# A change to a kernel

A Trainium2 kernel in Tile for eight cores. Each change is traced through the code before it is run; then its result is given, and at the end why.

## The inputs

From the reference program:

~~~python
D_MODEL = 1024
BATCH = 1
SEQ = 2048
DEPTH = 2
N_A_LAYERS = DEPTH // 2
N_B_LAYERS = DEPTH - N_A_LAYERS
CHUNK = 128
A_EXPAND = 2
A_WIDTH = A_EXPAND * D_MODEL
A_GROUPS = 16
A_GROUP_DIM = A_WIDTH // A_GROUPS
HEAD_DIM = 64
N_Q_HEADS = D_MODEL // HEAD_DIM
N_KV_HEADS = max(1, N_Q_HEADS // 8)
Q_PER_KV = N_Q_HEADS // N_KV_HEADS
B_WIDTH = N_Q_HEADS * HEAD_DIM
KV_WIDTH = N_KV_HEADS * HEAD_DIM
WINDOW = 128
ROPE_THETA = 10000.0
EPS = 1e-5
kernel_name = "yoco_gmlp_swa_sink_hybrid"
_drawn_inputs = setup_float32
def setup_float32(seed: int = 0) -> dict:
    key = jax.random.key(0)
    ks = jax.random.split(key, 20)
    f32 = jnp.float32
    nrm = lambda k, shp, sc: jax.random.normal(k, shp, f32) * sc
    return {
        "x": nrm(ks[0], (BATCH, SEQ, D_MODEL), 1.0),
        "a_norm_g": 1.0 + nrm(ks[1], (N_A_LAYERS, D_MODEL), 0.02),
        "a_w_in": nrm(ks[2], (N_A_LAYERS, D_MODEL, 3 * A_WIDTH), D_MODEL ** -0.5),
        "a_ln_g": 1.0 + nrm(ks[3], (N_A_LAYERS, A_WIDTH), 0.02),
        "a_ln_b": nrm(ks[4], (N_A_LAYERS, A_WIDTH), 0.02),
        "a_ws": nrm(ks[5], (N_A_LAYERS, A_GROUPS, CHUNK, CHUNK), 0.5 * CHUNK ** -0.5),
        "a_bs": 1.0 + nrm(ks[6], (N_A_LAYERS, A_GROUPS, CHUNK), 0.02),
        "a_w_out": nrm(ks[7], (N_A_LAYERS, A_WIDTH, D_MODEL), 0.5 * A_WIDTH ** -0.5),
        "kv_norm_g": 1.0 + nrm(ks[8], (D_MODEL,), 0.02),
        "w_kv": nrm(ks[9], (D_MODEL, 2 * KV_WIDTH), D_MODEL ** -0.5),
        "b_kv": nrm(ks[10], (2 * KV_WIDTH,), 0.02),
        "b_norm_g": 1.0 + nrm(ks[11], (N_B_LAYERS, D_MODEL), 0.02),
        "b_w_in": nrm(ks[12], (N_B_LAYERS, D_MODEL, 2 * B_WIDTH), D_MODEL ** -0.5),
        "b_bq": nrm(ks[13], (N_B_LAYERS, B_WIDTH), 0.02),
        "b_sinks": nrm(ks[14], (N_B_LAYERS, N_Q_HEADS), 1.0),
        "b_w_out": nrm(ks[15], (N_B_LAYERS, B_WIDTH, D_MODEL), B_WIDTH ** -0.5),
        "final_norm_g": 1.0 + nrm(ks[16], (D_MODEL,), 0.02),
    }
def setup_float32(seed=0):
    import zlib
    import numpy as np
    out = dict(_drawn_inputs(seed))
    spreads = {}
    factors = {'a_norm_g': 5.861,
     'a_ln_g': 8.0,
     'a_ln_b': 8.0,
     'a_bs': 8.0,
     'kv_norm_g': 8.0,
     'b_kv': 4.956,
     'b_norm_g': 8.0,
     'b_bq': 8.0,
     'b_sinks': 64.0,
     'final_norm_g': 8.179}
    for name, (base, spread) in spreads.items():
        noise = np.random.default_rng([zlib.crc32(name.encode()), seed]).standard_normal(out[name].shape)
        drawn = base * np.exp(spread * noise) if base else spread * noise
        out[name] = __import__('jax').numpy.asarray(drawn.astype(out[name].dtype))
    for name, factor in factors.items():
        out[name] = (out[name] * factor).astype(out[name].dtype)
    return out
def setup_inputs():
    return {k: jnp.asarray(v).astype(jnp.bfloat16) for k, v in setup_float32(0).items()}
~~~

## The kernel

This version passes the check below.

~~~python
import ml_dtypes
import numpy as np
from concourse import bass, mybir
from concourse.libnrt import PhysicalAddress, get_dma_mask_from_physical, logical_to_physical_core_id
BF = mybir.dt.bfloat16
F32 = mybir.dt.float32
ALU = mybir.AluOpType
ACT = mybir.ActivationFunctionType
AX = mybir.AxisListType
EPS = 1e-5
NEG = -1.0e30
def input_shard_spec():
    return {"x": (None, ("core_a", "core_b", "hbm"), None)}
def _tables():
    pos = np.arange(2048, dtype=np.float32)
    inv = (np.float32(10000.0) ** (-np.arange(0, 64, 2, dtype=np.float32) / np.float32(64))).astype(np.float32)
    ang = (pos[:, None] * inv[None, :]).astype(np.float32)
    cos, sin = np.cos(ang), np.sin(ang)
    t = np.concatenate([cos, cos, -sin, sin], axis=1).astype(np.float32)
    t = t.reshape(8, 2, 128, 128).transpose(0, 2, 1, 3).reshape(8, 128, 256)
    neg = np.zeros((8, 128, 1), np.float32)
    neg[0] = NEG / 64
    return np.ascontiguousarray(np.concatenate([t, neg], axis=2))
def _masks():
    p, f = np.arange(128)[:, None], np.arange(128)[None, :]
    mc, mp, ml = (f >= p), (f < p), (f <= p)
    m = np.concatenate([np.tile(mc, (1, 4)), np.tile(mp, (1, 4)), ml], axis=1)
    return np.ascontiguousarray(m.astype(ml_dtypes.bfloat16))
def kernel(tc, ins, outs):
    with tc.manual_schedule(engines={mybir.EngineType.PE, mybir.EngineType.Activation, mybir.EngineType.DVE}):
        _kernel(tc, ins, outs)
def _kernel(tc, ins, outs):
    nc = tc.nc
    out = outs[0]
    table = nc.inline_tensor(_tables(), name="rope_table")
    eye_t = nc.inline_tensor(np.eye(128, dtype=ml_dtypes.bfloat16), name="eye_table")
    mask_t = nc.inline_tensor(_masks(), name="mask_table")
    with tc.tile_pool(name="const", bufs=1) as cp, tc.tile_pool(name="work", bufs=2) as wk, \
            tc.tile_pool(name="wts", bufs=13) as wp, \
            tc.tile_pool(name="ps", bufs=1, space=bass.MemoryType.PSUM) as pp:
        def bank(i, shape, dt=F32):
            return pp.tile(shape, dt, tag=f"b{i}", name=f"ps{i}")
        ident = cp.tile([128, 128], BF, name="ident")
        nc.scalar.dma_start(ident[:], eye_t[:, :])
        gla = cp.tile([8, 128], BF, name="gla")
        x = cp.tile([128, 2, 1024], BF, name="x")
        nc.sync.dma_start(x[:, 0, :], ins["x"][0, 0:128, :])
        nc.sync.dma_start(gla[:], ins["a_norm_g"][0].rearrange("(k p) -> k p", p=128))
        nc.sync.dma_start(x[:, 1, :], ins["x"][0, 128:256, :])
        wv = ins["a_w_in"][0].rearrange("(k p) n -> p k n", p=128)
        def wload(view, k0, n0):
            t = wp.tile([128, 4, 512], BF, tag="w", name="w")
            nc.sync.dma_start(t[:], view[:, k0:k0 + 4, n0:n0 + 512])
            return t
        def wload_rows(view, f0):
            t = wp.tile([128, 2, 1024], BF, tag="w", name="wr")
            nc.sync.dma_start(t[:], view[:, f0:f0 + 2, :])
            return t
        Wv = []
        for nb in range(4):
            Wv.append([wload(wv, k0, 2048 + nb * 512) for k0 in (0, 4)])
            if nb == 1:
                ws = cp.tile([128, 16, 128], BF, name="ws", tag="T4a")
                nc.sync.dma_start(ws[:], ins["a_ws"][0].rearrange("g t s -> t g s"))
                bs_b = cp.tile([128, 2048], BF, name="bs_b", tag="T4c")
                nc.sync.dma_start(bs_b[:], ins["a_bs"][0].flatten().partition_broadcast(128))
        Wu, Wg = [], []
        for nb in range(4):
            Wg.append([wload(wv, k0, 4096 + nb * 512) for k0 in (0, 4)])
            Wu.append([wload(wv, k0, nb * 512) for k0 in (0, 4)])
        wov = ins["a_w_out"][0].rearrange("(k p) n -> p k n", p=128)
        Wo = [wload_rows(wov, f) for f in range(0, 16, 2)]
        wkv = cp.tile([128, 8, 256], BF, name="wkv")
        nc.sync.dma_start(wkv[:], ins["w_kv"][:].rearrange("(k p) n -> p k n", p=128))
        fg = cp.tile([128, 1024], BF, name="fg")
        nc.sync.dma_start(fg[:], ins["final_norm_g"][:].partition_broadcast(128))
        wbv = ins["b_w_in"][0].rearrange("(k p) n -> p k n", p=128)
        Wbq = [[wload(wbv, k0, nb * 512) for k0 in (0, 4)] for nb in range(2)]
        Wbg = [[wload(wbv, k0, 1024 + nb * 512) for k0 in (0, 4)] for nb in range(2)]
        wbo = ins["b_w_out"][0].rearrange("(k p) n -> p k n", p=128)
        Wbo = [wload_rows(wbo, f) for f in range(0, 8, 2)]
        masks = cp.tile([128, 1152], BF, name="masks")
        mc4 = masks[:, 0:512].rearrange("p (j f) -> p j f", j=4)
        mp4 = masks[:, 512:1024].rearrange("p (j f) -> p j f", j=4)
        mc = masks[:, 0:128]
        gl = cp.tile([48, 128], BF, name="gl")
        nc.gpsimd.dma_start(gl[16:32, :], ins["a_ln_g"][0].rearrange("(k p) -> k p", p=128))
        nc.gpsimd.dma_start(gl[32:48, :], ins["a_ln_b"][0].rearrange("(k p) -> k p", p=128))
        nc.gpsimd.dma_start(gl[0:8, :], ins["b_norm_g"][0].rearrange("(k p) -> k p", p=128))
        nc.gpsimd.dma_start(gl[8:16, :], ins["kv_norm_g"][:].rearrange("(k p) -> k p", p=128))
        nc.gpsimd.dma_start(masks[:], mask_t[:, :])
        bqr = cp.tile([1, 1024], BF, name="bqr")
        nc.gpsimd.dma_start(bqr[:], ins["b_bq"][:])
        bkvr = cp.tile([1, 256], BF, name="bkvr")
        nc.gpsimd.dma_start(bkvr[:], ins["b_kv"][:].rearrange("(o n) -> o n", o=1))
        sk = cp.tile([128, 16], BF, name="sk")
        nc.gpsimd.dma_start(sk[:], ins["b_sinks"][0].partition_broadcast(128))
        tab = cp.tile([128, 257], F32, name="tab")
        pid = nc.gpsimd.partition_id()
        nc.gpsimd.dma_start(tab[:], table[bass.ds(pid, 1), :, :].rearrange("o p n -> (o p) n"))
        mhalf = cp.tile([128, 1], F32, name="mhalf")
        nc.vector.memset(mhalf[:], -0.5)
        ones = cp.tile([128, 512], BF, name="ones")
        nc.vector.memset(ones[:], 1.0)
        ones_f = cp.tile([128, 128], F32, name="ones_f")
        nc.vector.memset(ones_f[:], 1.0)
        warm = bank(7, [128, 512])
        silu_table = cp.tile([128, 1], F32, name="silu_table")
        nc.scalar.activation(silu_table[:], mhalf[:], ACT.Silu)
        for _ in range(5):
            nc.tensor.matmul(warm[:], ones[:, 0:128], ones[:], start=True, stop=True)
        def pow_rs(dst, src, scale):
            t = wk.tile([128, 1], F32, tag="pw", name="pw")
            nc.vector.tensor_scalar(t[:], src, scale, EPS, ALU.mult, ALU.add)
            nc.gpsimd.tensor_tensor(dst, t[:], mhalf[:], ALU.pow)
        ga_ps = bank(6, [128, 8], BF)
        nc.tensor.transpose(ga_ps[:], gla[:], ident[0:8, 0:8])
        ag = cp.tile([128, 8], F32, name="ag")
        nc.vector.tensor_copy(ag[:], ga_ps[:])
        ident_f = cp.tile([128, 128], F32, name="ident_f")
        xT = cp.tile([128, 8, 256], BF, name="xT", tag="T4d")
        rx = cp.tile([128, 2], F32, name="rx")
        ssx = [wk.tile([128, 1], F32, tag="ss", name="ss") for c in range(2)]
        for c in range(2):
            junk = wk.tile([128, 1024], BF, tag="junk", name="junk", bufs=1)
            nc.scalar.activation(junk[:], x[:, c, :], ACT.Square, accum_out=ssx[c][:])
            for hh in range(2):
                tp = bank(c * 2 + hh, [128, 4, 128], BF)
                for k in range(4):
                    kk = hh * 4 + k
                    nc.tensor.transpose(tp[:, k, :], x[:, c, kk * 128:(kk + 1) * 128], ident[:])
                nc.vector.tensor_tensor(xT[:, hh * 4:hh * 4 + 4, c * 128:(c + 1) * 128], tp[:], ag[:, hh * 4:hh * 4 + 4].unsqueeze(2).to_broadcast([128, 4, 128]), ALU.mult)
        vraw_ = cp.tile([128, 2, 2048], F32, name="vraw", tag="T16")
        vraw = [vraw_[:, c, :] for c in range(2)]
        vst = [cp.tile([128, 4, 6], F32, name=f"vst{c}") for c in range(2)]
        vh_ = cp.tile([128, 2, 2048], BF, name="vh", tag="T8b")
        vh = [vh_[:, c, :] for c in range(2)]
        wsT = cp.tile([128, 16, 128], BF, name="wsT", tag="T4b")
        Cc = cp.tile([128, 16, 128], F32, name="Cc", tag="T8a")
        rx2 = cp.tile([128, 2], F32, name="rx2")
        rb = cp.tile([128, 256], F32, name="rb")
        gt = cp.tile([128, 48], F32, name="gt")
        gt32 = cp.tile([128, 16], F32, name="gt32")
        def vblock(nb):
            pss = [bank(4 + c if nb == 0 else nb * 2 % 4 + c, [128, 512]) for c in range(2)]
            for kh in ((0, 8),) if nb else ((0, 4), (4, 8)):
                for c in range(2):
                    for k in range(*kh):
                        nc.tensor.matmul(pss[c][:], xT[:, k, c * 128:(c + 1) * 128], Wv[nb][k // 4][:, k % 4, :], start=(k == 0), stop=(k == 7))
            for c in range(2):
                nc.scalar.copy(vraw[c][:, nb * 512:(nb + 1) * 512], pss[c][:])
                nc.vector.bn_stats(vst[c][:, nb, :], pss[c][:])
        vblock(0)
        for c in range(2):
            pow_rs(rx[:, c:c + 1], ssx[c][:], 1.0 / 1024)
        nc.vector.tensor_copy(ident_f[:], ident[:])
        nc.vector.tensor_tensor(rx2[:], rx[:], rx[:], ALU.mult)
        dgs = []
        for c in range(2):
            dg = wk.tile([128, 128], F32, tag="dg", name="dg")
            nc.vector.tensor_scalar(dg[:], ident_f[:], rx[:, c:c + 1], None, ALU.mult)
            dgs.append(dg)
        vblock(1)
        rb_ps = bank(7, [128, 256])
        for c in range(2):
            nc.tensor.matmul(rb_ps[:, c * 128:(c + 1) * 128], ones_f[:], dgs[c][:], start=True, stop=True)
        nc.scalar.copy(rb[:], rb_ps[:])
        gt_ps = bank(6, [128, 48], BF)
        nc.tensor.transpose(gt_ps[:], gl[:], ident[0:48, 0:48])
        nc.vector.tensor_copy(gt[:], gt_ps[:])
        lng, lnb = gt[:, 16:32], gt[:, 32:48]
        nc.vector.tensor_scalar(gt32[:], gt[:, 0:16], 32.0, None, ALU.mult)
        bg, kvg = gt32[:, 0:8], gt32[:, 8:16]
        for h in range(2):
            tp = bank(4 + h, [128, 8, 128], BF)
            for g in range(8):
                nc.tensor.transpose(tp[:, g, :], ws[:, h * 8 + g, :], ident[:])
            nc.vector.tensor_tensor(wsT[:, h * 8:h * 8 + 8, :], tp[:], mc.unsqueeze(1).to_broadcast([128, 8, 128]), ALU.mult)
        vblock(2)
        rss = {}
        for q in range(4):
            rss[q] = bank(4 + q, [128, 4, 128])
            nc.tensor.matmul(rss[q][:].rearrange("p a b -> p (a b)"), ones[:, 0:128], wsT[:, q * 4:q * 4 + 4, :].rearrange("p a b -> p (a b)"), start=True, stop=True)
        def make_cc(q):
            for g in range(4):
                gi = q * 4 + g
                nc.vector.scalar_tensor_tensor(Cc[:, gi, :], rss[q][:, g, :], lnb[:, gi:gi + 1], bs_b[:, gi * 128:(gi + 1) * 128], ALU.mult, ALU.add)
        for q in range(3):
            make_cc(q)
        vblock(3)
        mv = cp.tile([128, 2, 2], F32, name="mv")
        for c in range(2):
            nc.vector.bn_aggr(mv[:, c, :], vst[c][:].rearrange("p a b -> p (a b)"))
        sv_ = cp.tile([128, 2], F32, name="sv_")
        nc.vector.tensor_tensor(sv_[:], mv[:, :, 1], rx2[:], ALU.mult)
        nc.vector.tensor_scalar(sv_[:], sv_[:], EPS, None, ALU.add)
        rv = cp.tile([128, 2], F32, name="rv")
        nc.gpsimd.tensor_tensor(rv[:], sv_[:], mhalf[:].to_broadcast([128, 2]), ALU.pow)
        sc_ = cp.tile([128, 2], F32, name="sc_")
        nm = cp.tile([128, 1], F32, name="nm")
        def make_vh():
            nc.vector.tensor_tensor(sc_[:], rv[:], rx[:], ALU.mult)
            nc.vector.tensor_scalar(nm[:], mv[:, 1, 0:1], sc_[:, 1:2], -1.0, ALU.mult, ALU.mult)
            nc.vector.tensor_scalar(vh[0][:], vraw[0][:], mv[:, 0, 0:1], sc_[:, 0:1], ALU.subtract, ALU.mult)
            nc.scalar.activation(vh[1][:], vraw[1][:], ACT.Identity, bias=nm[:], scale=sc_[:, 1:2])
        yT = cp.tile([128, 16, 256], BF, name="yT", tag="T8c")
        uss = {}
        LAG = 3
        for i in range(16 + LAG):
            if i < 16:
                nb, co = i // 4, (i % 4) * 128
                ps_u, ps_g = bank(i % 2, [128, 256]), bank(2 + i % 2, [128, 256])
                for k in range(8):
                    nc.tensor.matmul(ps_g[:], Wg[nb][k // 4][:, k % 4, co:co + 128], xT[:, k, :], start=(k == 0), stop=(k == 7))
                for k in range(8):
                    nc.tensor.matmul(ps_u[:], Wu[nb][k // 4][:, k % 4, co:co + 128], xT[:, k, :], start=(k == 0), stop=(k == 7))
                gs = wk.tile([128, 256], F32, tag="gs", name="gs")
                nc.vector.tensor_tensor(gs[:], ps_g[:], rb[:], ALU.mult)
                sl = wk.tile([128, 256], F32, tag="sl", name="sl")
                nc.scalar.activation(sl[:], gs[:], ACT.Silu)
                us = wk.tile([128, 256], F32, tag="us", name="us", bufs=4)
                nc.vector.tensor_tensor(us[:], ps_u[:], sl[:], ALU.mult)
                uss[i] = us
                if i == 0:
                    make_vh()
                if i == 1:
                    make_cc(3)
            m = i - LAG
            if m >= 0:
                ps_s = bank(4 + (m + 2) % 4 if m < 14 else 4 + m % 2, [128, 256])
                for c in range(2):
                    nc.tensor.matmul(ps_s[:, c * 128:(c + 1) * 128], vh[c][:, m * 128:(m + 1) * 128], wsT[:, m, :], start=True, stop=True)
                s2 = wk.tile([128, 2, 128], F32, tag="s2", name="s2")
                nc.vector.scalar_tensor_tensor(s2[:], ps_s[:].rearrange("p (c t) -> p c t", c=2), lng[:, m:m + 1], Cc[:, m, :].unsqueeze(1).to_broadcast([128, 2, 128]), ALU.mult, ALU.add)
                s3 = wk.tile([128, 256], F32, tag="s3", name="s3", bufs=2)
                nc.gpsimd.tensor_tensor(s3[:], uss[m][:], rb[:], ALU.mult)
                nc.vector.tensor_tensor(yT[:, m, :], s2[:].rearrange("p c t -> p (c t)"), s3[:], ALU.mult)
        mli = cp.tile([128, 4, 128], mybir.dt.int32, name="mli")
        nc.vector.tensor_copy(mli[:], masks[:, 1024:1152].unsqueeze(1).to_broadcast([128, 4, 128]))
        skn = cp.tile([128, 16], F32, name="skn")
        for n in range(2):
            for hf in range(2):
                nc.vector.tensor_scalar(skn[:, n * 8 + hf * 4:n * 8 + hf * 4 + 4], sk[:, n * 8:n * 8 + 8].rearrange("p (j h) -> p h j", h=2)[:, hf, :], -1.0, None, ALU.mult)
        negr = cp.tile([128, 128], BF, name="negr")
        nc.vector.tensor_scalar(negr[:], ones[:, 0:128], tab[:, 256:257], None, ALU.mult)
        fg32 = cp.tile([128, 1024], F32, name="fg32", tag="T4e")
        nc.gpsimd.tensor_scalar(fg32[:], fg[:], 32.0, None, ALU.mult)
        hres = [cp.tile([128, 1024], F32, name=f"hres{c}") for c in range(2)]
        hsp = cp.tile([128, 4, 1024], BF, name="hsp", tag="T8b")
        hhi, hlo = [hsp[:, c, :] for c in range(2)], [hsp[:, 2 + c, :] for c in range(2)]
        hTk_ = cp.tile([128, 2, 8, 128], BF, name="hTk", tag="T4a")
        hTb_ = cp.tile([128, 2, 8, 128], BF, name="hTb", tag="T4b")
        hTk, hTb = [hTk_[:, c] for c in range(2)], [hTb_[:, c] for c in range(2)]
        def rnorm32(dst, pss, base, hr, after_first=None):
            s_ = [wk.tile([128, 1], F32, tag=f"ss{n}", name="ss") for n in range(2)]
            for n in range(2):
                sl_ = slice(n * 512, n * 512 + 512)
                nc.vector.tensor_tensor(hr[:, sl_], pss[n][:], base[:, sl_], ALU.add)
                junk = wk.tile([128, 512], BF, tag="junk2", name="junk2")
                nc.scalar.activation(junk[:], hr[:, sl_], ACT.Square, accum_out=s_[n][:])
                if n == 0 and after_first is not None:
                    after_first()
            t = wk.tile([128, 1], F32, tag="pw", name="pw")
            nc.vector.tensor_scalar(t[:], s_[0][:], s_[1][:], 1024 * EPS, ALU.add, ALU.add)
            nc.gpsimd.tensor_tensor(dst, t[:], mhalf[:], ALU.pow)
        def wa_mm(c, pss, f0, f1):
            for f in range(f0, f1):
                for n in range(2):
                    nc.tensor.matmul(pss[n][:], yT[:, f, c * 128:(c + 1) * 128], Wo[f // 2][:, f % 2, n * 512:(n + 1) * 512], start=(f == 0), stop=(f == 15))
        rhs_ = {}
        def hchain_a(c, pss):
            rhs_[c] = wk.tile([128, 1], F32, tag="rh", name="r")
            rnorm32(rhs_[c][:], pss, x[:, c, :], hres[c])
        def hchain_b(c):
            r = rhs_[c]
            for n in range(2):
                sl_ = slice(n * 512, n * 512 + 512)
                nc.scalar.activation(hhi[c][:, sl_], hres[c][:, sl_], ACT.Copy, scale=r[:])
                nc.vector.scalar_tensor_tensor(hlo[c][:, sl_], hres[c][:, sl_], r[:], hhi[c][:, sl_], ALU.mult, ALU.subtract)
        def transpose_h(c, k_first):
            for q in range(2):
                tp = bank(q, [128, 4, 128])
                for k in range(4):
                    kk = (q * 4 + k) * 128
                    nc.tensor.matmul(tp[:, k, :], hhi[c][:, kk:kk + 128], ident[:], start=True, stop=False)
                    nc.tensor.matmul(tp[:, k, :], hlo[c][:, kk:kk + 128], ident[:], start=False, stop=True)
                sl_ = slice(q * 4, q * 4 + 4)
                for which in ("kb" if k_first else "bk"):
                    if which == "b":
                        nc.vector.tensor_tensor(hTb[c][:, sl_, :], tp[:], bg[:, sl_].unsqueeze(2).to_broadcast([128, 4, 128]), ALU.mult)
                    else:
                        for k in range(4):
                            nc.scalar.activation(hTk[c][:, q * 4 + k, :], tp[:, k, :], ACT.Copy, scale=kvg[:, q * 4 + k:q * 4 + k + 1])
        kvb = [cp.tile([128, 384], BF, name=f"kvb{i}") for i in range(3)]
        def rope(dst_a, dst_b, ps, n, c):
            cosb = tab[:, c * 128:c * 128 + 64].unsqueeze(1).to_broadcast([128, n, 64])
            p3 = ps.rearrange("p (h d) -> p h d", d=64)
            b3 = dst_b.rearrange("p (h d) -> p h d", d=64)
            nc.vector.tensor_tensor(dst_a.rearrange("p (h d) -> p h d", d=64), p3, cosb, ALU.mult)
            for hf in range(2):
                s_ = tab[:, c * 128 + 64 + hf * 32:c * 128 + 96 + hf * 32].unsqueeze(1).to_broadcast([128, n, 32])
                nc.vector.tensor_tensor(b3[:, :, hf * 32:hf * 32 + 32], p3[:, :, (1 - hf) * 32:(2 - hf) * 32], s_, ALU.mult)
        krs = {}
        def kv_mm(c):
            ps = bank(2, [128, 256])
            for k in range(8):
                nc.tensor.matmul(ps[:], hTk[c][:, k, :], wkv[:, k, :], start=(k == 0), stop=False)
            nc.tensor.matmul(ps[:], ones[0:1, 0:128], bkvr[:], start=False, stop=True)
            nc.scalar.copy(kvb[1 + c][:, 256:384], ps[:, 128:256])
            krs[c] = ps
        def k_rope(c):
            ps = krs[c]
            ra = wk.tile([128, 128], F32, tag="ka", name="ra")
            rb_ = wk.tile([128, 128], F32, tag="kb", name="rb_")
            rope(ra[:], rb_[:], ps[:, 0:128], 2, c)
            kr = wk.tile([128, 2, 2, 64], BF, tag="kr", name="kr")
            for d in range(2):
                nc.vector.tensor_tensor(kr[:, :, d, :], ra[:].rearrange("p (h d) -> p h d", d=64), rb_[:].rearrange("p (h d) -> p h d", d=64), ALU.add)
            krs[c] = kr
        def k_tr(c):
            tp = bank(3, [128, 2, 128], BF)
            for h in range(2):
                nc.tensor.transpose(tp[:, h, :], krs[c][:, h, :, :].rearrange("p a b -> p (a b)"), ident[:])
            nc.scalar.copy(kvb[1 + c][:, 0:256], tp[:].rearrange("p a b -> p (a b)"))
        sg_ = cp.tile([128, 2, 1024], F32, name="sg", tag="T8a")
        sg = [sg_[:, c] for c in range(2)]
        def gate(c, n):
            ps = bank(6 + n, [128, 512])
            for k in range(8):
                nc.tensor.matmul(ps[:], hTb[c][:, k, :], Wbg[n][k // 4][:, k % 4, :], start=(k == 0), stop=(k == 7))
            nc.scalar.activation(sg[c][:, n * 512:(n + 1) * 512], ps[:], ACT.Silu)
        qT_ = cp.tile([128, 4, 4, 128], BF, name="qT", tag="T4c")
        qT = [[qT_[:, 2 * c + n] for n in range(2)] for c in range(2)]
        qrs = {}
        def q_mm(c, n):
            ps = bank(6 + n, [128, 512])
            for k in range(8):
                nc.tensor.matmul(ps[:], hTb[c][:, k, :], Wbq[n][k // 4][:, k % 4, :], start=(k == 0), stop=False)
            nc.tensor.matmul(ps[:], ones[0:1, 0:128], bqr[:, n * 512:(n + 1) * 512], start=False, stop=True)
            qrs[c, n] = ps
        def q_rope(c, n):
            ps = qrs[c, n]
            a = wk.tile([128, 512], F32, tag="qa", name="qa")
            b = wk.tile([128, 512], F32, tag="qb", name="qb")
            rope(a[:], b[:], ps[:], 8, c)
            qr = wk.tile([128, 512], BF, tag="qr", name="qr")
            nc.gpsimd.tensor_tensor(qr[:], a[:], b[:], ALU.add)
            qrs[c, n] = qr
        def q_tr(c, n, bk):
            tp = bank(bk, [128, 4, 128], BF)
            for j in range(4):
                nc.tensor.transpose(tp[:, j, :], qrs[c, n][:, j * 128:(j + 1) * 128], ident[:])
            nc.scalar.copy(qT[c][n][:], tp[:])
        yy = cp.tile([128, 4, 1024], BF, name="yy", tag="T8c")
        yB = [yy[:, c] for c in range(2)]
        units = [(c, n, hf) for c in (1, 0) for n in range(2) for hf in range(2)]
        st = {}
        def hs(t, n, hf):
            return t[:, n * 512:(n + 1) * 512].rearrange("p (j h d) -> p h j d", h=2, d=64)[:, hf, :, :]
        def scores(u):
            c, n, hf = units[u]
            prev, cur = kvb[c], kvb[c + 1]
            rows = slice(hf * 64, hf * 64 + 64)
            b0 = u % 2 * 2
            pps, cps = bank(b0, [128, 4, 128]), bank(b0 + 1, [128, 4, 128])
            for j in range(4):
                if c == 0:
                    nc.tensor.matmul(pps[:, j, :], ones[rows, 0:128], negr[rows, 0:128], start=True, stop=False)
                nc.tensor.matmul(pps[:, j, :], qT[c][n][rows, j, :], prev[rows, n * 128:(n + 1) * 128], start=(c != 0), stop=True)
            for j in range(4):
                nc.tensor.matmul(cps[:, j, :], qT[c][n][rows, j, :], cur[rows, n * 128:(n + 1) * 128], start=True, stop=True)
            st[u] = dict(pps=pps, cps=cps)
        def select(u):
            s = st[u]
            nc.vector.copy_predicated(s["pps"][:].rearrange("p a b -> p (a b)"), mli[:].rearrange("p a b -> p (a b)"), s["cps"][:].rearrange("p a b -> p (a b)"))
        def rowmax(u):
            s = st[u]
            s["mx"] = wk.tile([128, 4], F32, tag="mx", name="mx")
            nc.vector.reduce_max(s["mx"][:], s["pps"][:], AX.X)
        def negmax(u):
            c, n, hf = units[u]
            s = st[u]
            s0 = n * 8 + hf * 4
            nb = wk.tile([128, 4], F32, tag="nb", name="nb")
            nc.vector.scalar_tensor_tensor(nb[:], s["mx"][:], -0.125, skn[:, s0:s0 + 4], ALU.mult, ALU.min)
            es = wk.tile([128, 4], F32, tag="es", name="es")
            nc.gpsimd.tensor_tensor(es[:], nb[:], skn[:, s0:s0 + 4], ALU.subtract)
            s["nb"], s["es"] = nb, es
        def exps(u):
            c, n, hf = units[u]
            s = st[u]
            P = wk.tile([128, 4, 128], BF, tag="P", name="P")
            dn = wk.tile([128, 4], F32, tag="dn", name="dn")
            for j in range(4):
                nc.scalar.activation(P[:, j, :], s["pps"][:, j, :], ACT.Exp, bias=s["nb"][:, j:j + 1], scale=0.125, accum_out=dn[:, j:j + 1])
            nc.scalar.activation(s["es"][:], s["es"][:], ACT.Exp)
            den = wk.tile([128, 4], F32, tag="den", name="den")
            nc.gpsimd.tensor_tensor(den[:], dn[:], s["es"][:], ALU.add)
            s["P"], s["den"] = P, den
        def p_tr(u):
            c, n, hf = units[u]
            s = st[u]
            tp = bank(4, [128, 4, 128], BF)
            for j in range(4):
                nc.tensor.transpose(tp[:, j, :], s["P"][:, j, :], ident[:])
            pr = wk.tile([128, 4, 128], BF, tag="pr", name="pr")
            nc.scalar.copy(pr[:], tp[:])
            s["pr"] = pr
        def recip(u):
            c, n, hf = units[u]
            s = st[u]
            den = s["den"]
            nc.vector.reciprocal(den[:], den[:])
            sd = wk.tile([128, 4, 64], F32, tag="sd", name="sd")
            nc.gpsimd.tensor_tensor(sd[:], hs(sg[c], n, hf), den[:].unsqueeze(2).to_broadcast([128, 4, 64]), ALU.mult)
            s["sd"] = sd
        def pmask(u):
            s = st[u]
            pr = s["pr"]
            pTc = wk.tile([128, 4, 128], BF, tag="pTc", name="pTc")
            pTp = wk.tile([128, 4, 128], BF, tag="pTp", name="pTp")
            nc.vector.tensor_tensor(pTc[:], pr[:], mc4, ALU.mult)
            nc.vector.tensor_tensor(pTp[:], pr[:], mp4, ALU.mult)
            s["pTc"], s["pTp"] = pTc, pTp
        def pv(u):
            c, n, hf = units[u]
            s = st[u]
            vp = kvb[c][:, 256 + n * 64:256 + n * 64 + 64]
            vc = kvb[c + 1][:, 256 + n * 64:256 + n * 64 + 64]
            o = bank(5, [128, 4, 64])
            for j in range(4):
                nc.tensor.matmul(o[:, j, :], s["pTp"][:, j, :], vp, start=True, stop=False)
                nc.tensor.matmul(o[:, j, :], s["pTc"][:, j, :], vc, start=False, stop=True)
            s["o"] = o
        def y_out(u):
            c, n, hf = units[u]
            s = st[u]
            nc.vector.tensor_tensor(hs(yB[c], n, hf), s["o"][:], s["sd"][:], ALU.mult)
        yBT = [yy[:, 2 + c].rearrange("p (k r) -> p k r", k=8) for c in range(2)]
        fo_ = cp.tile([128, 2, 1024], BF, name="fo", tag="T4d")
        fo = [fo_[:, c] for c in range(2)]
        def y_tr(c, n):
            tp = bank(4, [128, 4, 128], BF)
            for k in range(4):
                kk = (n * 4 + k) * 128
                nc.tensor.transpose(tp[:, k, :], yB[c][:, kk:kk + 128], ident[:])
            nc.scalar.copy(yBT[c][:, n * 4:n * 4 + 4, :], tp[:])
        def wb_mm(c, n, ps, k0, k1):
            for k in range(k0, k1):
                nc.tensor.matmul(ps[:], yBT[c][:, k, :], Wbo[k // 2][:, k % 2, n * 512:(n + 1) * 512], start=(k == 0), stop=(k == 7))
        fin = {}
        def final_a(c, pss):
            h2 = wk.tile([128, 1024], F32, tag="h2", name="h2", bufs=1)
            r = wk.tile([128, 1], F32, tag="rh", name="r")
            h2g = wk.tile([128, 512], F32, tag="h2g", name="h2g", bufs=1)
            rnorm32(r[:], pss, hres[c], h2, lambda: nc.gpsimd.tensor_tensor(h2g[:], h2[:, 0:512], fg32[:, 0:512], ALU.mult))
            fin[c] = h2, r, h2g
        def final_b(c):
            h2, r, h2g = fin[c]
            nc.scalar.activation(fo[c][:, 0:512], h2g[:], ACT.Copy, scale=r[:])
            nc.vector.scalar_tensor_tensor(fo[c][:, 512:1024], h2[:, 512:1024], r[:], fg32[:, 512:1024], ALU.mult, ALU.mult)
        gath = [cp.tile([128, 8, 1024], BF, name=f"gath{c}", tag=["T16", "gath1"][c]) for c in range(2)]
        with tc.collective(replica_groups=[list(range(8))], shared_outs=[kvb[0][:], gath[0][:], gath[1][:]], sems=4) as cc:
            def send_halo():
                for arm in tc.SwitchCoreId([mybir.EngineType.Pool], n=512):
                    rank = arm.logical % 8
                    nxt = logical_to_physical_core_id(arm.logical - rank + (rank + 1) % 8, arm.node_id_4)
                    pa = PhysicalAddress.from_phys(nxt, node_id=arm.node_id_4)
                    mask = get_dma_mask_from_physical(arm.pa.phys, nxt)
                    cc.remote_dma(kvb[0][:], kvb[2][:], remote_sem=cc.sems[0], pid=pa.pnc, routing_id=pa.rid, dma_engine_mask=mask)
                    prv = logical_to_physical_core_id(arm.logical - rank + (rank + 7) % 8, arm.node_id_4)
                    cc.wait_inc(cc.sems[0], bin(get_dma_mask_from_physical(prv, arm.pa.phys)).count("1"), acquire=[kvb[0][:]])
            def store(c, parts):
                for arm in tc.SwitchCoreId([mybir.EngineType.Pool, mybir.EngineType.SP], n=512):
                    rank = arm.logical % 8
                    dstc = logical_to_physical_core_id(arm.logical - rank, arm.node_id_4)
                    if rank == 0:
                        nc.sync.dma_start(out[0, c * 128:(c + 1) * 128, :], fo[c][:])
                        tot = 0
                        for r in range(1, 8):
                            sp = logical_to_physical_core_id(arm.logical + r, arm.node_id_4)
                            tot += bin(get_dma_mask_from_physical(sp, dstc)).count("1")
                        dv = out[0].rearrange("(r c p) n -> c p r n", r=8, c=2)[c]
                        for s, n0, n1 in parts:
                            cc.wait_inc(cc.sems[s], tot, acquire=[gath[c][:, :, n0:n1]])
                            nc.sync.dma_start(dv[:, 1:8, n0:n1], gath[c][:, 1:8, n0:n1])
                    else:
                        pa = PhysicalAddress.from_phys(dstc, node_id=arm.node_id_4)
                        mask = get_dma_mask_from_physical(arm.pa.phys, dstc)
                        for s, n0, n1 in parts:
                            cc.remote_dma(gath[c][:, rank, n0:n1], fo[c][:, n0:n1], remote_sem=cc.sems[s], pid=pa.pnc, routing_id=pa.rid, dma_engine_mask=mask)
            def ps2(b0):
                return [bank(b0 + n, [128, 512]) for n in range(2)]
            p1 = ps2(6)
            wa_mm(1, p1, 0, 16)
            hchain_a(1, p1)
            hchain_b(1)
            p0 = ps2(4)
            wa_mm(0, p0, 0, 13)
            transpose_h(1, False)
            wa_mm(0, p0, 13, 16)
            hchain_a(0, p0)
            q_mm(1, 0)
            q_rope(1, 0)
            kv_mm(1)
            hchain_b(0)
            k_rope(1)
            q_mm(1, 1)
            q_rope(1, 1)
            k_tr(1)
            send_halo()
            q_tr(1, 0, 4)
            transpose_h(0, True)
            gate(1, 0)
            q_tr(1, 1, 5)
            kv_mm(0)
            k_rope(0)
            gate(1, 1)
            k_tr(0)
            gate(0, 0)
            scores(0)
            select(0)
            gate(0, 1)
            rowmax(0)
            negmax(0)
            wbp = {}
            def filler(t):
                if t == 1:
                    q_mm(0, 0)
                    q_rope(0, 0)
                elif t == 2:
                    q_mm(0, 1)
                    q_rope(0, 1)
                elif t == 3:
                    q_tr(0, 0, 4)
                elif t == 4:
                    q_tr(0, 1, 4)
                elif t == 6:
                    y_tr(1, 0)
                    y_tr(1, 1)
                    wbp[1] = ps2(6)
                    wb_mm(1, 0, wbp[1][0], 0, 8)
                elif t == 7:
                    wb_mm(1, 1, wbp[1][1], 0, 8)
                elif t == 8:
                    final_a(1, wbp[1])
                    y_tr(0, 0)
                    wbp[0] = ps2(6)
                    for n in range(2):
                        wb_mm(0, n, wbp[0][n], 0, 4)
                elif t == 9:
                    final_b(1)
            exps(0)
            for t in range(1, 11):
                if t < 8:
                    scores(t)
                    select(t)
                if 0 <= t - 3:
                    y_out(t - 3)
                if t < 8:
                    rowmax(t)
                if 0 <= t - 1 < 8:
                    recip(t - 1)
                if t < 8:
                    negmax(t)
                filler(t)
                if 0 <= t - 1 < 8:
                    p_tr(t - 1)
                if 0 <= t - 2 < 8:
                    pv(t - 2)
                if t < 8:
                    exps(t)
                if 0 <= t - 1 < 8:
                    pmask(t - 1)
                if t == 9:
                    store(1, [(1, 0, 1024)])
            y_tr(0, 1)
            for n in range(2):
                wb_mm(0, n, wbp[0][n], 4, 8)
            final_a(0, wbp[0])
            final_b(0)
            store(0, [(2, 0, 512), (3, 512, 1024)])
~~~

## The check

Each version is built for the chip and then run in the instruction-level simulator with its race detector on. The run must end, and the outputs must be finite and agree with the reference within bounds. A version can fail by a data race, a semaphore race, a deadlock, NaN or inf, wrong values, a read of memory that it has not written, or a refusal by the build. The simulator fills memory that was never written with NaN and refuses most reads of bytes that still belong to an earlier tile. Tile gives a tile its slot at its first write; tiles of one tag take their slots in the order in which the code first writes them, while other ready work may be reordered; a deadlock over slots is found when the kernel is built. The race detector takes semaphore waits and drains, with what follows from them, as order. Queue order serves between TensorE's matmuls and transposes, except in the row-tile case below; on another engine it does not order a compute instruction's write after an earlier compute instruction's read, whatever the distance. It also counts as data races, when nothing orders them, two engines on one PSUM bank and 32-partition quadrant, reads included; two matmuls from different row tiles of one tiling mode into one bank and quadrant; and two Pool instructions in which different Q7 cores both read or both write the same 16 partitions, the cores being counted from each operand's start partition. A wait on an engine's compute instruction covers its earlier compute instructions. Most reads of SBUF or PSUM bytes last written under another tensor's name are refused, padding included.

## Change 1, to the kernel above

~~~diff
--- before.py
+++ after.py
@@ -24,7 +24,7 @@
 def _masks():
     p, f = np.arange(128)[:, None], np.arange(128)[None, :]
     mc, mp, ml = (f >= p), (f < p), (f <= p)
-    m = np.concatenate([np.tile(mc, (1, 4)), np.tile(mp, (1, 4)), ml], axis=1)
+    m = np.concatenate([mc, mp, ml], axis=1)
     return np.ascontiguousarray(m.astype(ml_dtypes.bfloat16))
 def kernel(tc, ins, outs):
     with tc.manual_schedule(engines={mybir.EngineType.PE, mybir.EngineType.Activation, mybir.EngineType.DVE}):
@@ -61,9 +61,7 @@
             Wv.append([wload(wv, k0, 2048 + nb * 512) for k0 in (0, 4)])
             if nb == 1:
                 ws = cp.tile([128, 16, 128], BF, name="ws", tag="T4a")
-                nc.sync.dma_start(ws[:], ins["a_ws"][0].rearrange("g t s -> t g s"))
-                bs_b = cp.tile([128, 2048], BF, name="bs_b", tag="T4c")
-                nc.sync.dma_start(bs_b[:], ins["a_bs"][0].flatten().partition_broadcast(128))
+                nc.sync.dma_start(ws[:].rearrange("p a s -> p (a s)"), ins["a_ws"][0].rearrange("g (a b) s -> (g a) (b s)", a=8))
         Wu, Wg = [], []
         for nb in range(4):
             Wg.append([wload(wv, k0, 4096 + nb * 512) for k0 in (0, 4)])
@@ -79,9 +77,9 @@
         Wbg = [[wload(wbv, k0, 1024 + nb * 512) for k0 in (0, 4)] for nb in range(2)]
         wbo = ins["b_w_out"][0].rearrange("(k p) n -> p k n", p=128)
         Wbo = [wload_rows(wbo, f) for f in range(0, 8, 2)]
-        masks = cp.tile([128, 1152], BF, name="masks")
-        mc4 = masks[:, 0:512].rearrange("p (j f) -> p j f", j=4)
-        mp4 = masks[:, 512:1024].rearrange("p (j f) -> p j f", j=4)
+        masks = cp.tile([128, 384], BF, name="masks")
+        mc4 = masks[:, 0:128].unsqueeze(1).to_broadcast([128, 4, 128])
+        mp4 = masks[:, 128:256].unsqueeze(1).to_broadcast([128, 4, 128])
         mc = masks[:, 0:128]
         gl = cp.tile([48, 128], BF, name="gl")
         nc.gpsimd.dma_start(gl[16:32, :], ins["a_ln_g"][0].rearrange("(k p) -> k p", p=128))
@@ -89,6 +87,9 @@
         nc.gpsimd.dma_start(gl[0:8, :], ins["b_norm_g"][0].rearrange("(k p) -> k p", p=128))
         nc.gpsimd.dma_start(gl[8:16, :], ins["kv_norm_g"][:].rearrange("(k p) -> k p", p=128))
         nc.gpsimd.dma_start(masks[:], mask_t[:, :])
+        early = cp.tile([128, 2, 2048], BF, name="early", tag="gath1")
+        bsr, bsb = early[0:1, 0, :], early[:, 1, :].rearrange("p (g t) -> p g t", g=16)
+        nc.gpsimd.dma_start(bsr, ins["a_bs"][0].rearrange("(o g) t -> o (g t)", o=1))
         bqr = cp.tile([1, 1024], BF, name="bqr")
         nc.gpsimd.dma_start(bqr[:], ins["b_bq"][:])
         bkvr = cp.tile([1, 256], BF, name="bkvr")
@@ -173,21 +174,30 @@
         bg, kvg = gt32[:, 0:8], gt32[:, 8:16]
         for h in range(2):
             tp = bank(4 + h, [128, 8, 128], BF)
-            for g in range(8):
-                nc.tensor.transpose(tp[:, g, :], ws[:, h * 8 + g, :], ident[:])
-            nc.vector.tensor_tensor(wsT[:, h * 8:h * 8 + 8, :], tp[:], mc.unsqueeze(1).to_broadcast([128, 8, 128]), ALU.mult)
+            for r in range(8):
+                nc.tensor.transpose(tp[:, r, :], ws[:, h * 8 + r, :], ident[:])
+            nc.vector.tensor_tensor(
+                wsT[:].rearrange("p g (a b) -> p b g a", b=16)[:, h * 8:h * 8 + 8],
+                tp[:].rearrange("p b (g a) -> p b g a", a=8),
+                mc.rearrange("p (a b) -> p b a", b=16)[:, h * 8:h * 8 + 8, :].unsqueeze(2).to_broadcast([128, 8, 16, 8]), ALU.mult)
         vblock(2)
         rss = {}
-        for q in range(4):
-            rss[q] = bank(4 + q, [128, 4, 128])
-            nc.tensor.matmul(rss[q][:].rearrange("p a b -> p (a b)"), ones[:, 0:128], wsT[:, q * 4:q * 4 + 4, :].rearrange("p a b -> p (a b)"), start=True, stop=True)
+        def cc_mm(q):
+            rs, bb = bank(4 + q % 2 * 2, [128, 4, 128]), bank(5 + q % 2 * 2, [128, 4, 128])
+            nc.tensor.matmul(rs[:].rearrange("p a b -> p (a b)"), ones[:, 0:128], wsT[:, q * 4:q * 4 + 4, :].rearrange("p a b -> p (a b)"), start=True, stop=True)
+            nc.tensor.matmul(bb[:].rearrange("p a b -> p (a b)"), ones[0:1, 0:128], bsr[:, q * 512:(q + 1) * 512], start=True, stop=True)
+            nc.scalar.copy(bsb[:, q * 4:q * 4 + 4, :], bb[:])
+            rss[q] = rs
         def make_cc(q):
             for g in range(4):
                 gi = q * 4 + g
-                nc.vector.scalar_tensor_tensor(Cc[:, gi, :], rss[q][:, g, :], lnb[:, gi:gi + 1], bs_b[:, gi * 128:(gi + 1) * 128], ALU.mult, ALU.add)
-        for q in range(3):
+                nc.vector.scalar_tensor_tensor(Cc[:, gi, :], rss[q][:, g, :], lnb[:, gi:gi + 1], bsb[:, gi, :], ALU.mult, ALU.add)
+        for q in range(2):
+            cc_mm(q)
             make_cc(q)
         vblock(3)
+        for q in range(2, 4):
+            cc_mm(q)
         mv = cp.tile([128, 2, 2], F32, name="mv")
         for c in range(2):
             nc.vector.bn_aggr(mv[:, c, :], vst[c][:].rearrange("p a b -> p (a b)"))
@@ -223,11 +233,11 @@
                 uss[i] = us
                 if i == 0:
                     make_vh()
-                if i == 1:
-                    make_cc(3)
+                if i in (1, 2):
+                    make_cc(i + 1)
             m = i - LAG
             if m >= 0:
-                ps_s = bank(4 + (m + 2) % 4 if m < 14 else 4 + m % 2, [128, 256])
+                ps_s = bank(4 + m % 4, [128, 256])
                 for c in range(2):
                     nc.tensor.matmul(ps_s[:, c * 128:(c + 1) * 128], vh[c][:, m * 128:(m + 1) * 128], wsT[:, m, :], start=True, stop=True)
                 s2 = wk.tile([128, 2, 128], F32, tag="s2", name="s2")
@@ -236,7 +246,7 @@
                 nc.gpsimd.tensor_tensor(s3[:], uss[m][:], rb[:], ALU.mult)
                 nc.vector.tensor_tensor(yT[:, m, :], s2[:].rearrange("p c t -> p (c t)"), s3[:], ALU.mult)
         mli = cp.tile([128, 4, 128], mybir.dt.int32, name="mli")
-        nc.vector.tensor_copy(mli[:], masks[:, 1024:1152].unsqueeze(1).to_broadcast([128, 4, 128]))
+        nc.vector.tensor_copy(mli[:], masks[:, 256:384].unsqueeze(1).to_broadcast([128, 4, 128]))
         skn = cp.tile([128, 16], F32, name="skn")
         for n in range(2):
             for hf in range(2):
@@ -332,12 +342,15 @@
         qT_ = cp.tile([128, 4, 4, 128], BF, name="qT", tag="T4c")
         qT = [[qT_[:, 2 * c + n] for n in range(2)] for c in range(2)]
         qrs = {}
+        def q_parts(c, n):
+            ps = bank(6 + n, [128, 512])
+            qrs[c, n] = ps
+            for k in range(8):
+                yield nc.tensor.matmul(ps[:], hTb[c][:, k, :], Wbq[n][k // 4][:, k % 4, :], start=(k == 0), stop=False)
+            yield nc.tensor.matmul(ps[:], ones[0:1, 0:128], bqr[:, n * 512:(n + 1) * 512], start=False, stop=True)
         def q_mm(c, n):
-            ps = bank(6 + n, [128, 512])
-            for k in range(8):
-                nc.tensor.matmul(ps[:], hTb[c][:, k, :], Wbq[n][k // 4][:, k % 4, :], start=(k == 0), stop=False)
-            nc.tensor.matmul(ps[:], ones[0:1, 0:128], bqr[:, n * 512:(n + 1) * 512], start=False, stop=True)
-            qrs[c, n] = ps
+            for _ in q_parts(c, n):
+                pass
         def q_rope(c, n):
             ps = qrs[c, n]
             a = wk.tile([128, 512], F32, tag="qa", name="qa")
@@ -439,15 +452,18 @@
         yBT = [yy[:, 2 + c].rearrange("p (k r) -> p k r", k=8) for c in range(2)]
         fo_ = cp.tile([128, 2, 1024], BF, name="fo", tag="T4d")
         fo = [fo_[:, c] for c in range(2)]
-        def y_tr(c, n):
-            tp = bank(4, [128, 4, 128], BF)
-            for k in range(4):
-                kk = (n * 4 + k) * 128
+        def y_tr(c, ns, bk):
+            tp = bank(bk, [128, 4 * len(ns), 128], BF)
+            for k in range(4 * len(ns)):
+                kk = (ns[0] * 4 + k) * 128
                 nc.tensor.transpose(tp[:, k, :], yB[c][:, kk:kk + 128], ident[:])
-            nc.scalar.copy(yBT[c][:, n * 4:n * 4 + 4, :], tp[:])
-        def wb_mm(c, n, ps, k0, k1):
+            nc.scalar.copy(yBT[c][:, ns[0] * 4:ns[0] * 4 + 4 * len(ns), :], tp[:])
+        def wb_parts(c, n, ps, k0, k1):
             for k in range(k0, k1):
-                nc.tensor.matmul(ps[:], yBT[c][:, k, :], Wbo[k // 2][:, k % 2, n * 512:(n + 1) * 512], start=(k == 0), stop=(k == 7))
+                yield nc.tensor.matmul(ps[:], yBT[c][:, k, :], Wbo[k // 2][:, k % 2, n * 512:(n + 1) * 512], start=(k == 0), stop=(k == 7))
+        def wb_mm(*args):
+            for _ in wb_parts(*args):
+                pass
         fin = {}
         def final_a(c, pss):
             h2 = wk.tile([128, 1024], F32, tag="h2", name="h2", bufs=1)
@@ -491,7 +507,7 @@
                             cc.remote_dma(gath[c][:, rank, n0:n1], fo[c][:, n0:n1], remote_sem=cc.sems[s], pid=pa.pnc, routing_id=pa.rid, dma_engine_mask=mask)
             def ps2(b0):
                 return [bank(b0 + n, [128, 512]) for n in range(2)]
-            p1 = ps2(6)
+            p1 = [bank(0, [128, 512]), bank(2, [128, 512])]
             wa_mm(1, p1, 0, 16)
             hchain_a(1, p1)
             hchain_b(1)
@@ -506,77 +522,77 @@
             hchain_b(0)
             k_rope(1)
             q_mm(1, 1)
-            q_rope(1, 1)
+            q_tr(1, 0, 4)
+            transpose_h(0, True)
             k_tr(1)
             send_halo()
-            q_tr(1, 0, 4)
-            transpose_h(0, True)
+            q_rope(1, 1)
             gate(1, 0)
             q_tr(1, 1, 5)
             kv_mm(0)
             k_rope(0)
             gate(1, 1)
+            gate(0, 0)
             k_tr(0)
-            gate(0, 0)
+            gate(0, 1)
             scores(0)
-            select(0)
-            gate(0, 1)
-            rowmax(0)
-            negmax(0)
             wbp = {}
-            def filler(t):
-                if t == 1:
-                    q_mm(0, 0)
+            queue = [q_parts(0, 0), q_parts(0, 1)]
+            def fill(count):
+                for _ in range(count):
+                    while queue:
+                        try:
+                            next(queue[0])
+                            break
+                        except StopIteration:
+                            queue.pop(0)
+            for t in range(8):
+                select(t)
+                if t == 2:
                     q_rope(0, 0)
-                elif t == 2:
-                    q_mm(0, 1)
+                if t == 3:
                     q_rope(0, 1)
-                elif t == 3:
-                    q_tr(0, 0, 4)
-                elif t == 4:
-                    q_tr(0, 1, 4)
-                elif t == 6:
-                    y_tr(1, 0)
-                    y_tr(1, 1)
-                    wbp[1] = ps2(6)
-                    wb_mm(1, 0, wbp[1][0], 0, 8)
-                elif t == 7:
-                    wb_mm(1, 1, wbp[1][1], 0, 8)
-                elif t == 8:
-                    final_a(1, wbp[1])
-                    y_tr(0, 0)
-                    wbp[0] = ps2(6)
-                    for n in range(2):
-                        wb_mm(0, n, wbp[0][n], 0, 4)
-                elif t == 9:
-                    final_b(1)
-            exps(0)
-            for t in range(1, 11):
-                if t < 8:
-                    scores(t)
-                    select(t)
-                if 0 <= t - 3:
-                    y_out(t - 3)
-                if t < 8:
-                    rowmax(t)
-                if 0 <= t - 1 < 8:
+                    q_tr(0, 0, 6)
+                if t == 4:
+                    q_tr(0, 1, 7)
+                if t == 6:
+                    y_tr(1, (0, 1), 6)
+                    wbp[1] = [bank(7, [128, 512]), bank(6, [128, 512])]
+                    queue += [wb_parts(1, n, wbp[1][n], 0, 8) for n in range(2)]
+                if t:
+                    fill(3)
+                if t < 7:
+                    scores(t + 1)
+                if t >= 2:
+                    y_out(t - 2)
+                rowmax(t)
+                if t:
                     recip(t - 1)
-                if t < 8:
-                    negmax(t)
-                filler(t)
-                if 0 <= t - 1 < 8:
+                negmax(t)
+                if t:
                     p_tr(t - 1)
-                if 0 <= t - 2 < 8:
-                    pv(t - 2)
-                if t < 8:
-                    exps(t)
-                if 0 <= t - 1 < 8:
+                exps(t)
+                fill(4 if t else 9)
+                if t:
                     pmask(t - 1)
-                if t == 9:
-                    store(1, [(1, 0, 1024)])
-            y_tr(0, 1)
+                    pv(t - 1)
+            y_out(6)
+            recip(7)
+            p_tr(7)
+            fill(99)
+            pmask(7)
+            y_tr(0, (0,), 3)
+            wbp[0] = [bank(0, [128, 512]), bank(1, [128, 512])]
+            pv(7)
+            for n in range(2):
+                wb_mm(0, n, wbp[0][n], 0, 4)
+            y_out(7)
+            final_a(1, wbp[1])
+            y_tr(0, (1,), 4)
+            final_b(1)
             for n in range(2):
                 wb_mm(0, n, wbp[0][n], 4, 8)
+            store(1, [(1, 0, 1024)])
             final_a(0, wbp[0])
             final_b(0)
             store(0, [(2, 0, 512), (3, 512, 1024)])
~~~

### Trace

1. Hunks in order.
- `_masks`: table [128,1152] becomes [128,384] (mc, mp, ml).
- `ws` load: new layout into tag T4a; `bs_b` (tag T4c) is gone.
- `masks` tile [128,384]; `mc4`, `mp4` become step-0 broadcasts.
- `early` [128,2,2048] BF under tag `gath1`; `bsr` is its row 0, `bsb` its second half; new Pool DMA of `a_bs`.
- `wsT` build: 3 free dims.
- `cc_mm`: banks 4/5 and 6/7; `make_cc` 0, 1 early, 2, 3 at i = 1, 2.
- `ps_s` bank 4 + m%4; `mli` slice 256:384.
- `q_parts`, `wb_parts` generators; `y_tr(c, ns, bk)`.
- `p1` on banks 0 and 2; `send_halo` now ahead of `q_rope(1,1)`; attention loop rewritten with `fill`; `store(1)` moved to the end.

2. Masks. `mask_t` and the tile are both [128,384]. mc is columns 0:128, mp 128:256, ml 256:384; `mli` reads `masks[:, 256:384]`. `mc4` is [128,1,128] broadcast to [128,4,128], a step-0 read, and `pmask` takes the same shape as `pr`. The tiled table held four identical copies, so the values agree.

3. Does the new `ws` layout still give wsT[s,g,t]? Source `"g (a b) s -> (g a) (b s)"`, a=8: t = 16a+b, partition p = 8g+a, column 128b+s. The g step is 16384 = 8 × 2048, so (g a) merges at step 2048; (b s) is contiguous; both sides are [128,2048]. The transpose of `ws[:, h*8+r, :]` gives tp[s, r, 8g+a] for b = 8h+r. Output `wsT "p g (a b) -> p b g a"` at b = 8h+r is element 128g+16a+b, which is t = 16a+b. The mask view `"p (a b) -> p b a"` reads mc[s,16a+b], thus t >= s. For g=3, a=2, b=9 (h=1, r=1): p=26, t=41, from a_ws[3,41,:]. Correct.

4. Is that `tensor_tensor` legal? The shape is [128,8,16,8] for all three: three free dims after the partition, steps (1,128,16) out, (128,8,1) PSUM in, (1,0,16) mask. The Trainium skill describes this instruction's layout as three 3-D patterns, with partitions carried by a separate channel count; three free dims fit. One operand is PSUM, read as bf16; the output is SBUF. Together h=0 and h=1 write b 0..7 and 8..15, so all of wsT is written before `cc_mm` or `ps_s` reads it.

5. `bsr` and `bsb`. `a_bs[0]` [16,128] becomes [1,2048], matching `early[0:1, 0, :]`. `cc_mm` multiplies `ones[0:1, 0:128]` (K=1) by 512 columns into one fp32 bank: bs broadcast to 128 partitions, exact, then `nc.scalar.copy(bsb[:, q*4:q*4+4, :], bb[:])`, exact in bf16. `make_cc` reads `bsb[:, gi, :]`, group q, after that copy. Only partition 0 of half 0 is written and only that is read.

6. Banks of `cc_mm`. q=0: 4,5; q=1: 6,7; q=2: 4,5; q=3: 6,7. The earlier users, `tp` on 4/5, `gt_ps` on 6 and `rb_ps` on 7, are read before. `make_cc(0)` and `make_cc(1)` run before q=2,3 are written; vblock(3) uses 6%4 = 2, so banks 2,3. `make_cc(2)` is at i=1 and `make_cc(3)` at i=2; the first `ps_s` is at i=3, m=0, bank 4. Bank 6 is next taken at m=2, i=5. No tile is overtaken while a later line still reads it, so no slot cycle. rs and bb are in different banks, so the K=1 row tile does not share a bank with the K=128 matmul.

7. Tag `gath1`: `early` is 8192 B, `gath[1]` 16384 B, so the slot stays at 16384 B. `bs_b` and 768 columns of `masks` vanish; space does not grow. Could a peer write core 0's `gath[1]` while `early` is still read? `early` is last used by `make_cc(3)` at i=2. `gath[1]` is in `shared_outs`, entered afterwards, as `gath[0]` is behind `vraw` under T16. Its release depends on all accessors, and the language ties peers to the collective's ready signals. A peer's store also needs fo[1], built after that peer's halo wait for its predecessor. The builder's handshake lines are not printed; nothing printed omits this access from it. Core 0 reads only slots 1:8, which the peers write as `gath`.

8. Banks after the loop. The last `ps_s` are m=12..15 on 4..7. `p1` is on 0 and 2, whose last ps_u/ps_g were i=14. `hchain_a(1)` reads p1 before `transpose_h(1)` takes 0,1 and `kv_mm(1)` takes 2. p0 on 4,5 is read by `hchain_a(0)` before `q_tr(1, 0, 4)` and `q_tr(1, 1, 5)`. `q_mm(1,1)` on bank 7 is read by `q_rope(1,1)` before `gate(1,1)`. Bank 6: q(1,0), gate(1,0), gate(0,0), each read before the next.

9. Does moving `send_halo` before `q_rope(1,1)` block Pool in a ring? The halo needs kvb[2], from `kv_mm(1)` and `k_tr(1)`, both earlier. Each core sends before it waits, and no send depends on a received halo. The Pool add of `q_rope(1,1)` only starts later. kvb[0] is first read by `scores(4)` at t=3, after `acquire`. No cycle.

10. `fill` by hand. q_parts has 9 yields. t=0: fill(9) finishes q(0,0) on bank 6. t=1: fill(3) pops it and issues q(0,1) k=0..2; fill(4) issues k=3..6. t=2: `q_rope(0,0)`, then fill(3) issues k=7 and the bias, and empties the queue. t=3: `q_rope(0,1)` reads a complete sum; `q_tr(0, 0, 6)` reuses bank 6 after its rope; then scores(4) finds qT[0][0]. t=4: `q_tr(0, 1, 7)`; scores(6) follows at t=5. t=6: 16 wb matmuls queued; t=6 issues 7, t=7 issues 7, fill(99) the last 2. Thus wbp[1] is complete before `final_a(1)`. A wb bank order of [7,6] puts n=0 on 7, matching `pss[n]`.

11. Score banks: u uses 0,1 or 2,3 by parity. `scores(t+1)` follows exps(t-1) and select(t-1), the previous users. hf also equals u%2, so row tiles 0 and 64 keep separate banks. p_tr uses only bank 4, pv bank 5; y_out(t-2) reads o before pv(t-1) overwrites it in the same trip. The two-slot tags P, pr, sd and den are each consumed within one trip.

12. y chain. At t=6 y_out(0..3) are done (y_out(3) at t=5), so `y_tr(1, (0, 1), 6)` reads written yB[1]; its tile of 8×128 bf16 is 2048 B, one bank, copied out before wbp[1][1] takes bank 6. `y_tr(0, (0,), 3)` needs y_out(4), y_out(5): t=6, 7; bank 3's cps of unit 7 was read by select(7). wbp[0] on 0,1 follows unit 6. `y_tr(0, (1,), 4)` follows y_out(6), y_out(7), and writes k 4..7 before `wb_mm` 4..8.

13. Ends. `final_b(1)` precedes `final_a(0)`, so the one-slot `h2` and `h2g` are free. `store(1)` uses sem 1, `store(0)` sems 2 and 3, with unchanged totals; peers send sem 1 without waiting on rank 0's store.

14. Weighing: no step ended in a fault. The riskiest new access is the remote write to `gath[1]` over `early`, closed by `shared_outs=[kvb[0][:], gath[0][:], gath[1][:]]` coming after the last `make_cc(3)`; the next riskiest is the three-free-dim `wsT` write. The forecast is that the version passes.

Verdict before the run: it passes the check (chance of passing: 87 in 100).

### Result

The version passed the check.

## Why change 1 passed

A near version deadlocked:

~~~text
concourse.bass_interp.DeadlockException: Deadlock detected!
Tile ps6_2801 (needed by I-2802, InstMatmult from kernel.py::459) is waiting for a slot of tag 'b6' of pool 'ps' (bufs=1); all of that tag's slots are held by ps6_2676.
If the tiles on a line above must be live at the same time, raise bufs= for their tag or give some of them another tag.
Core 0, ins I-2803, InstMatmult from kernel.py::459 deadlocked waiting for instruction I-2802, InstMatmult from kernel.py::459 to start in instruction I-2803
Core 0, ins I-2804, InstMatmult from kernel.py::459 deadlocked waiting for instruction I-2802, InstMatmult from kernel.py::459 to start in instruction I-2804
[cut]
~~~

From that version to this one:

~~~diff
--- before.py
+++ after.py
@@ -582,5 +582,5 @@
             fill(99)
             pmask(7)
-            y_tr(0, (0,), 6)
+            y_tr(0, (0,), 3)
             wbp[0] = [bank(0, [128, 512]), bank(1, [128, 512])]
             pv(7)
~~~

The near version breaks at the PSUM bank given to the first transpose of the c=0 half. At t == 6, `wbp[1] = [bank(7, [128, 512]), bank(6, [128, 512])]` queues two accumulations, both complete once `fill(99)` has run. They are read only in `final_a(1, wbp[1])`, after `y_out(7)`.

The near version wrote `y_tr(0, (0,), 6)`. The message says that tag `b6` has `bufs=1`, that `ps6_2801` waits for it and that `ps6_2676` holds it. Line 459 is the transpose in `y_tr`, and the tile of that tag written just before `y_tr(0, (0,), 6)` is `wbp[1][1]`, so that is the holder.

The cycle follows from the code. Under `manual_schedule`, TensorE keeps the written order, so `pv(7)` sits behind the blocked transposes. `y_out(7)` needs `pv(7)`, and VectorE reaches `final_a(1)` only after `y_out(7)`. Yet only `final_a(1)` frees bank 6. The message shows the first link, later TensorE matmuls waiting for I-2802 to start; its rest is cut.

`y_tr(0, (0,), 3)` takes a bank whose last tile is unit 7's `cps` (`b0 = 7 % 2 * 2`, so bank 3). That tile is read only by `select(7)`, earlier on VectorE and needing nothing after this transpose. The deciding rule, one slot per bank tag held until its last reader, comes from the message and `bufs=1`.

The trace in hindsight. The forecast was right. Step 12 decided it: "bank 3's cps of unit 7 was read by select(7)". Step 14 ranked other risks first and did not mention that bank 6 was still held by `wbp[1][1]`.

Step 11 is false where it says P, pr, sd and den are "each consumed within one trip". That holds only for `pr`. `exps(t)` writes P and den in trip t, and `p_tr` and `recip` read them in trip t+1; `sd` from `recip(t-1)` in trip t is read by `y_out(t-1)` in trip t+1. Two slots still suffice.

Step 9 argues as if the halo wait stood in Pool's queue. `cc.wait_inc` without options only declares the count and itself holds no engine; this core's later use of `kvb[0]`, first in `scores(4)`, waits for it. Its conclusion that there is no cycle stands.

Step 7 rested on unprinted handshake lines, and step 4 on layout legality; the pass settles both for this checker, not for a chip.

To carry over. When a transpose is given a PSUM bank in a manually scheduled kernel, find that bank's last reader and check that it does not depend on TensorE work written after the transpose.
